# A change to a kernel

A Trainium2 kernel in raw Bass. Each change is traced through the code before it is run; then its result is given, and at the end why.

## The inputs

From the reference program:

~~~python
D_MODEL = 1024
BATCH = 1
SEQ = 512
DEPTH = 1
HEAD_DIM = 64
N_MOBA_HEADS = 6
N_FOX_HEADS = 6
CONV_CH = 256
MOBA_W = N_MOBA_HEADS * HEAD_DIM
FOX_W = N_FOX_HEADS * HEAD_DIM
MIX_W = MOBA_W + FOX_W + CONV_CH
SPLIT_SIZES = [MOBA_W, MOBA_W, MOBA_W, FOX_W, FOX_W, FOX_W, N_FOX_HEADS, CONV_CH, CONV_CH, CONV_CH]
IN_W = int(sum(SPLIT_SIZES))
SPLIT_IDX = [int(v) for v in np.cumsum(SPLIT_SIZES)[:-1]]
MOBA_BLOCK = 256
MOBA_TOPK = 3
MOBA_Q_CHUNK = 32
FOX_Q_BLOCK = 128
CONV_WIDTH = 3
REL_BUCKETS = 32
REL_MAX_DIST = 128
D_FF = -(-8 * D_MODEL // (3 * 256)) * 256
RMS_EPS = 1e-6
kernel_name = "hybrid_moba_fox_shortconv_block"
_drawn_inputs = setup_inputs
def setup_inputs(seed: int = 0) -> dict:
    key = jax.random.key(seed)
    ks = jax.random.split(key, 14)
    f32 = jnp.float32
    nrm = lambda k, shape, s: (jax.random.normal(k, shape, f32) * s).astype(f32)
    return {
        "x": nrm(ks[0], (BATCH, SEQ, D_MODEL), 1.0),
        "w_in": nrm(ks[1], (DEPTH, D_MODEL, IN_W), D_MODEL ** -0.5),
        "b_f": 2.0 + nrm(ks[2], (DEPTH, N_FOX_HEADS), 0.1),
        "conv_w": nrm(ks[3], (DEPTH, CONV_WIDTH, CONV_CH), CONV_WIDTH ** -0.5),
        "w_out": nrm(ks[4], (DEPTH, MIX_W, D_MODEL), MIX_W ** -0.5),
        "rel_bias": nrm(ks[5], (REL_BUCKETS, N_MOBA_HEADS), 0.5),
        "g_pre_mix": 1.0 + nrm(ks[6], (DEPTH, D_MODEL), 0.05),
        "g_post_mix": 1.0 + nrm(ks[7], (DEPTH, D_MODEL), 0.05),
        "g_pre_ffn": 1.0 + nrm(ks[8], (DEPTH, D_MODEL), 0.05),
        "g_post_ffn": 1.0 + nrm(ks[9], (DEPTH, D_MODEL), 0.05),
        "w_gate": nrm(ks[10], (DEPTH, D_MODEL, D_FF), D_MODEL ** -0.5),
        "w_up": nrm(ks[11], (DEPTH, D_MODEL, D_FF), D_MODEL ** -0.5),
        "w_down": nrm(ks[12], (DEPTH, D_FF, D_MODEL), D_FF ** -0.5),
    }
def setup_inputs(seed=0):
    import zlib
    import numpy as np
    out = dict(_drawn_inputs(seed))
    spreads = {}
    factors = {'b_f': 18.787}
    for name, (base, spread) in spreads.items():
        noise = np.random.default_rng([zlib.crc32(name.encode()), seed]).standard_normal(out[name].shape)
        drawn = base * np.exp(spread * noise) if base else spread * noise
        out[name] = __import__('jax').numpy.asarray(drawn.astype(out[name].dtype))
    for name, factor in factors.items():
        out[name] = (out[name] * factor).astype(out[name].dtype)
    return out
~~~

## The kernel

This version passes the check below. Parts that the changes do not touch are left out, as marked.

~~~python
from contextlib import ExitStack
import concourse.bass as bass
from concourse import mybir
ALU = mybir.AluOpType
ACT = mybir.ActivationFunctionType
F32 = mybir.dt.float32
F32R = mybir.dt.float32r
BF16 = mybir.dt.bfloat16
P = 128
SEQ = 512
D = 1024
TT = SEQ // P
KT = D // P
DH = 64
N_MOBA = 6
N_FOX = 6
# ... lines 17 to 20 left out
FT = D_FF // P
# ... lines 22 to 28 left out
LO_COL = 32
# ... lines 30 to 36 left out
DOWN_GROUPS = ((3, 5), (5, 7), (7, 9), (9, 11), (0, 2), (2, 3))
DG = len(DOWN_GROUPS)
# ... lines 39 to 47 left out
PLAIN = 2
SP_PAIRS = FT - PLAIN
LAST_Q = SP_PAIRS - 1
HALF = SEQ // 2
HK = KT // 2
A11, A12, A22, S1, S2, S3, S4 = range(7)
# ... lines 54 to 57 left out
SBANKS = ((0, 1, 4, 5), (2, 3, 6, 7))
PROJ = (0, 1)
SBANK = (2, 3)
TBANK = (4, 5)
OBANK = 6
VTBANK = 7
XT_BANKS = (2, 3, 4, 5, 6, 7, 2, 3)
WARM = (16, 1, 2, 0)
MIX_BANKS = (2, 0, 2, 0)
# ... lines 67 to 70 left out
F_GROUP = 3
# ... lines 72 to 76 left out
def slot_groups(u):
# ... lines 78 to 80 left out
    return unit_group(U_WOUT - 4 + slot) + 1 if isinstance(slot, int) else 0
# ... lines 82 to 88 left out
def finished(g):
    if g < 0:
        return []
    p, s = divmod(g, 8)
    if p < PAIRS - 1:
        return [group(p + 1, j) for j in range(3) if (8 * j + 7) // 3 == s]
    if p == PAIRS - 1:
        return [CONV_GROUP + m for m in range(6) if (8 * m + 7) // 6 == s]
    return []
def splits_at(g):
    if g < 0:
        return []
    p, s = divmod(g, 8)
    if p < PAIRS - 1:
        return [u for at, u in ((0, 3 * p + 5), (1, 3 * p + 6), (5, 3 * p + 7)) if at == s]
    return [3 * PAIRS + 2 + g - 8 * (PAIRS - 1)]
def hybrid_block(nc, x, w_in_units, w_f, b_f, conv_w, w_out, rel_bias, bucket_onehot, g_pre_mix, g_post_mix,
                 g_pre_ffn, g_post_ffn, w_gate_units, w_up_units, w_down, out):
    rel_rows = nc.dram_tensor("rel_rows", (N_MOBA, REL), F32, kind="Internal")
    cum_rows = nc.dram_tensor("cum_rows", (N_FOX, SEQ), F32, kind="Internal")
    x1_rows = nc.dram_tensor("x1_rows", (SEQ, D), F32, kind="Internal")
    with ExitStack() as ctx:
        def sem(name):
            return ctx.enter_context(nc.semaphore(name))
        base = (nc.sbuf_base + 63) // 64 * 64
        KB = 1024
        def at(name, offset, shape, dt=F32):
            return nc.alloc_sbuf_tensor_at(name, shape, dt, offset=base + offset)
        o = 0
        x_sb = at("x_sb", o, [P, TT, D])
# ... lines 119 to 124 stand in the diff
        cat_hi = at("cat_hi", o, [P, KT, SEQ], F32R)
        cat_lo = at("cat_lo", o + 16 * KB, [P, KT, SEQ], F32R)
        tok_hi = at("tok_hi", o, [P, 4, HK, HALF], F32R)
        tok_f = at("tok_f", o + 16 * KB, [P, 4, HK, HALF])
        tok_lo = at("tok_lo", o + 16 * KB, [P, 4, HK, HALF], F32R)
        o += 32 * KB
        raw = [at(f"raw{n}", o + 4 * KB * n, [P, KT, P]) for n in range(RAW)]; o += 4 * KB * RAW
        w_hi = [at(f"w_hi{n}", o + 8 * KB * n, [P, KT, P], F32R) for n in range(4)]
        w_lo = [at(f"w_lo{n}", o + 8 * KB * n + 4 * KB, [P, KT, P], F32R) for n in range(4)]; o += 32 * KB
        a = o
        v_hl = [at("v_hl0", a, [P, TT, 2, P], F32R), at("v_hl1", a + 56 * KB, [P, TT, 2, P], F32R)]
        o_sum = at("o_sum", a + 60 * KB, [P, SEQ])
        vT = at("vT", a + 6 * KB, [P, SEQ])
        logits = at("logits", a + 8 * KB, [P, 2, SEQ])
        probs = [at("probs0", a + 12 * KB, [P, SEQ]), at("probs1", a + 14 * KB, [P, SEQ])]
        pT_hi = at("pT_hi", a + 16 * KB, [P, TT, SEQ], F32R)
        pT_lo = at("pT_lo", a + 24 * KB, [P, TT, SEQ], F32R)
        xn = at("xn", a + 16 * KB, [P, TT, D])
        squares = at("squares", a, [P, D])
        q_hl, q_lh, k_hl = [None] * 2, [None] * 2, [None] * 2
        for s in range(2):
            q_hl[s] = at(f"q_hl{s}", a + (32 + 12 * s) * KB, [P, 2, SEQ], F32R)
            q_lh[s] = at(f"q_lh{s}", a + (36 + 12 * s) * KB, [P, 2, SEQ], F32R)
            k_hl[s] = at(f"k_hl{s}", a + (40 + 12 * s) * KB, [P, 2, SEQ], F32R)
        conv_c = at("conv_c", a + 32 * KB, [P, SEQ])
        conv_y = at("conv_y", a + 34 * KB, [P, SEQ])
        conv_o = at("conv_o", a + 36 * KB, [P, SEQ])
        conv_u = at("conv_u", a + 38 * KB, [P, 2 + SEQ])
# ... lines 153 to 163 left out
        silu_g = at("silu_g", a + 59 * KB, [P, 2, SEQ])
        form_hi = [at("form_hi0", 96 * KB, [P, 7, HK, P], F32R), at("form_hi1", 0, [P, 7, HK, P], F32R)]
        form_lo = [at("form_lo0", a + 44 * KB, [P, 7, HK, P], F32R), at("form_lo1", 112 * KB, [P, 7, HK, P], F32R)]
        sum_f = at("sum_f", a + 63 * KB, [P, 4, HK, P])
        down_x = at("down_x", 74 * KB, [P, DK, SEQ])
        down_y = at("down_y", 48 * KB, [P, DK, SEQ])
        down_s = at("down_s", 0, [P, DK, HALF])
        da_hi = [at("da_hi0", 96 * KB, [P, DK, HALF], F32R), at("da_hi1", 16 * KB, [P, DK, HALF], F32R)]
        da_lo = [at("da_lo0", a + 44 * KB, [P, DK, HALF], F32R), at("da_lo1", 27 * KB, [P, DK, HALF], F32R)]
# ... lines 173 to 211 left out
        bank = ctx.enter_context(nc.psum_tensor("bank", [P, 8, SEQ], F32))
# ... lines 213 to 277 left out
        silu_done = sem("silu_done")
        act_done = sem("act_done")
        down_in = {"x": [sem(f"down_x_in{g}") for g in range(DG)], "y": [sem(f"down_y_in{g}") for g in range(DG)]}
        down_added = {"x": [sem(f"down_x_added{g}") for g in range(DG)],
                      "y": [sem(f"down_y_added{g}") for g in range(DG)]}
        down_sum = sem("down_sum")
        da_hi_done = sem("da_hi_done")
        da_lo_done = sem("da_lo_done")
        dw_hi_done = sem("dw_hi_done")
        dw_lo_done = sem("dw_lo_done")
        dw_used = sem("dw_used")
        down_tile = sem("down_tile")
        kept = sem("kept")
        joined = sem("joined")
        u3_done = sem("u3_done")
        c_scaled = sem("c_scaled")
        half_sq_done = sem("half_sq_done")
        half_eps_done = sem("half_eps_done")
        half_scaled = sem("half_scaled")
        y_done = sem("y_done")
        x1_out = [sem(f"x1_out{t}") for t in range(TT)]
        x1_back = sem("x1_back")
        h2_f_done = sem("h2_f_done")
        tok_sum = sem("tok_sum")
        tok_hi_done = sem("tok_hi_done")
        tok_lo_done = sem("tok_lo_done")
        form_sum = sem("form_sum")
        form_rest_sum = sem("form_rest_sum")
        form_hi_done = sem("form_hi_done")
# ... lines 307 to 312 stand in the diff
            return {SQ1: t + 1, SQ2: TT + 2 * t + 1, SQ3: TT + 2 * t + 2, SQ4: 3 * TT + t + 1}[n]
        def down_block(f_half, n_half, g):
            k0, k1 = DOWN_GROUPS[g]
            return w_down[P * (DK * f_half + k0):P * (DK * f_half + k1),
                          SEQ * n_half:SEQ * (n_half + 1)].rearrange("(k p) n -> p k n", p=P)
        def down_raw(s):
            n, g = divmod(s, DG)
            which, by, count = DOWN_SOURCE[n]
            k0, k1 = DOWN_GROUPS[g]
            return ((down_x, down_y)[which == "y"][:, k0:k1, :], (down_in if by == "in" else down_added)[which][g],
                    16 * count)
        def down_form(n):
            first, second = slice(0, HALF), slice(HALF, SEQ)
            if n == 0:
                return act[:, 0:DK, first]
            if n == 1:
                return act[:, DK:FT, first]
            if n == 6:
                return act[:, DK:FT, second]
            return down_s[:, :, :]
        def raw_count(q):
            return 16 * ((U_GU + 2 * PLAIN + 2 * q) // RAW + 1)
        def halves_of(u):
            return raw[u][:, :, :].rearrange("p (h k) n -> p h k n", h=2)
        def split_slot(u):
            if U_WOUT <= u < U_GU:
                slot = WOUT_SLOT[u - U_WOUT]
                if isinstance(slot, int):
                    return w_hi[slot], w_lo[slot]
# ... lines 342 to 347 left out
        def _(sp):
# ... lines 349 to 369 left out
            for j in range(2 * PLAIN + 4):
                load(U_GU + j, unit((w_gate_units, w_up_units)[j % 2], j // 2), U_GU + j - RAW + 1)
            with sp.Fori(1, SP_PAIRS // 2) as i:
                for par in range(2):
                    sp.wait_ge(form_lo_done, i * 8 + 4 * (par - 1))
                    for n, w in enumerate((w_gate_units, w_up_units)):
                        load(U_GU + 2 * par + n,
                             w[bass.ds(i * 2 + (par + PLAIN), 1)].rearrange("o p (k n) -> (o p) k n", n=P))
            def load_down(which, f_half, n_half, g):
                k0, k1 = DOWN_GROUPS[g]
                dst = (down_x, down_y)[which == "y"]
                sp.dma_start(dst[:, k0:k1, :], down_block(f_half, n_half, g)).then_inc(down_in[which][g], 16)
            for g in range(DG):
                if g % 2 == 0 and g < 4:
                    sp.wait_ge(form_lo_done, 4 * (SP_PAIRS - 1 + g // 2))
                if g == 4:
                    sp.wait_ge(prod, 7 * SP_PAIRS)
# ... lines 387 to 406 left out
        def _(pool):
# ... lines 408 to 474 left out
            def token_sums():
                first, second = h2_f[1], h2_f[3]
                cols = slice(P, HALF)
                b11, b21 = first[:, 0:HK, :], first[:, HK:KT, :]
                b12, b22 = second[:, 0:HK, :], second[:, HK:KT, :]
# ... lines 480 to 488 left out
            def weight_sums(par, read):
# ... lines 490 to 492 left out
                a11 = gate[:, 0:HK, :]
                a21, a22 = up[:, 0:HK, :], up[:, HK:KT, :]
                nc.gpsimd.tensor_tensor(sum_f[:, 0, :, :], a21, a22, ALU.add).then_inc(form_sum, 1)
# ... lines 496 to 503 left out
            with pool.Fori(1, SP_PAIRS // 2) as i:
# ... lines 505 to 509 left out
            def add_down(which, f_half, n_half, n, g):
                k0, k1 = DOWN_GROUPS[g]
                dst = (down_x, down_y)[which == "y"]
                pool.wait_ge(dw_lo_done, DG * n + g + 1)
                pool.dma_start(dst[:, k0:k1, :], down_block(f_half, n_half, g), accum_op=ALU.add
# ... lines 515 to 525 left out
        def _(act_e):
            def split(u, value=None):
# ... lines 528 to 530 left out
                nc.scalar.copy(hi[:, :, :], raw[u % RAW][:, :, :]).then_inc(hi_done, 1)
# ... lines 532 to 543 left out
            for k in range(KT):
                act_e.wait_ge(xT_done, k + 1)
                nc.scalar.activation(hn_hi[:, k, :], bank[:, XT_BANKS[k], :], ACT.Copy,
# ... lines 547 to 552 left out
            nc.scalar.copy(wf_hl[:, :, 0:N_FOX], wf_raw[:, :, :]).then_inc(wf_hi_done, 1)
# ... lines 554 to 568 left out
            def evac_v(p):
# ... lines 570 to 572 left out
                nc.scalar.copy(v_hl[p % 2][:, :, :, 0:DH],
                               bank[:, VTBANK, :].rearrange("p (j h d) -> p j h d", j=TT, h=2)).then_inc(v_hi_done, 1)
            def evac_pT(g):
# ... lines 576 to 579 left out
                nc.scalar.copy(pT_hi[:, 0:i + 1, P * i:P * (i + 1)],
                               bank[:, TBANK[g % 2], 0:P * (i + 1)].rearrange("p (j q) -> p j q", q=P)
                               ).then_inc(pT_hi_done, 1)
            def evac_o_top(head):
# ... lines 584 to 586 left out
                nc.scalar.copy(o_top[:, :], bank[DH:P, OBANK, :]).then_inc(o_top_done, 1)
            def evac_o(p):
                act_e.wait_ge(o_summed, 2 * p + 2)
                nc.scalar.copy(cat_hi[:, p, :], o_sum[:, :]).then_inc(o_hi, 1)
# ... lines 591 to 600 left out
            for g in range(STEPS + 2):
# ... lines 602 to 632 left out
                if g - 8 * (PAIRS - 1) in conv_hi_at:
                    c = conv_hi_at[g - 8 * (PAIRS - 1)]
                    act_e.wait_ge(proj_read, CONV_GROUP + 3 * c + 3)
                    nc.scalar.copy(cat_hi[:, 6 + c, :], conv_o[:, :]).then_inc(conv_hi, 1)
# ... lines 637 to 645 left out
            def evac_h2(t):
                for b in range(2):
                    act_e.wait_ge(h2T_done, 2 * t + b + 1)
                    src = bank[:, TBANK[b], :].rearrange("p (k q) -> p k q", q=P)
                    nc.scalar.copy(hn_hi[:, 4 * b:4 * b + 4, P * t:P * (t + 1)], src).then_inc(h2_hi, 1)
                    if b == 0:
                        act_e.wait_ge(x1_out[t], 16)
                    nc.scalar.copy(h2_f[t][:, 4 * b:4 * b + 4, :], src).then_inc(h2_f_done, 1)
# ... lines 654 to 666 left out
            def silu(f, par):
                act_e.wait_ge(gate_done, f + 1)
                nc.scalar.activation(silu_g[:, par, :], bank[:, GU_BANKS[par][0], :], ACT.Silu).then_inc(silu_done, 1)
            def down_hi(s):
# ... lines 671 to 674 left out
                k0, k1 = DOWN_GROUPS[s % DG]
                nc.scalar.copy(dw_hi[s % DSLOTS][:, 0:k1 - k0, :], src).then_inc(dw_hi_done, 1)
            def down_form_hi(n):
                if n == 1:
                    act_e.wait_ge(act_done, FT)
                if 2 <= n <= 5:
                    act_e.wait_ge(down_sum, 2 * (n - 1))
                if n >= 2:
                    act_e.wait_ge(dw_used, DG * (n - 1))
                nc.scalar.copy(da_hi[n % 2][:, :, :], down_form(n)).then_inc(da_hi_done, 1)
            def keep(n, dst):
                b = DOWN_CHAIN[n][0]
                act_e.wait_ge(dw_used, DG * (n + 1))
                nc.scalar.copy(dst[:, :, :], bank[:, b:b + 2, :]).then_inc(kept, 1)
            def gate_hi(par, read, used):
                if used is not None:
                    act_e.wait_ge(prod, used)
                act_e.wait_ge(raw_in[2 * par], read)
                nc.scalar.copy(form_hi[par][:, A11:A12 + 1, :, :], halves_of(2 * par)).then_inc(form_hi_done, 1)
            def sum_hi(par, first, count):
                if first == S3:
                    act_e.wait_ge(form_sum, count)
                act_e.wait_ge(form_rest_sum, count - (first == S1))
                nc.scalar.copy(form_hi[par][:, first:first + 2, :, :], sum_f[:, first - S1:first - S1 + 2, :, :]
                               ).then_inc(form_hi_done, 1)
            def up_hi(par, read):
                act_e.wait_ge(raw_in[2 * par + 1], read)
                nc.scalar.copy(form_hi[par][:, A22, :, :], raw[2 * par + 1][:, HK:KT, :]).then_inc(form_hi_done, 1)
            def silu_second(q, par):
                act_e.wait_ge(post, q * 5 + (C12 + 1))
                nc.scalar.activation(silu_g[:, par, HALF:SEQ], sp_g2[:, :], ACT.Silu).then_inc(silu_done, 1)
            def keep_p1(q, par):
# ... lines 707 to 718 stand in the diff
                    gate_hi(par, read, None if isinstance(q, int) and q < 2 else (q - 1) * 7)
                if tail:
                    sum_hi(par, S1, q * 2 + 2)
                    sum_hi(par, S3, q * 2 + 2)
                    up_hi(par, read)
            forms(0, 0)
            act_e.wait_ge(tok_sum, 8)
            for n in (T2, T3, T1, T4):
                nc.scalar.copy(tok_hi[:, n, :, :], tok_f[:, n, :, :]).then_inc(tok_hi_done, 1)
            for f in range(PLAIN):
                silu(f, f)
            def turn(q, par):
                more = not isinstance(q, int) or q < LAST_Q
                if more:
                    if isinstance(q, int) and q == 0:
                        act_e.wait_ge(h2_lo, 2 * TT)
                        act_e.wait_ge(up_done, PLAIN)
                    forms(q + 1, 1 - par, tail=False)
                else:
                    act_e.wait_ge(prod, 7 * LAST_Q)
                if not isinstance(q, int) or q >= 1:
                    silu_second(q - 1, 1 - par)
                keep_p1(q, par)
                if more:
                    forms(q + 1, 1 - par, head=False)
                else:
                    down_form_hi(0)
                    act_e.wait_ge(form_lo_done, 4 * SP_PAIRS)
# ... lines 747 to 751 left out
            with act_e.Fori(1, SP_PAIRS // 2 - 1) as i:
                for par in range(2):
                    turn(i * 2 + par, par)
            for q in (LAST_Q - 1, LAST_Q):
                turn(q, q % 2)
            silu_second(LAST_Q, LAST_Q % 2)
            act_e.wait_ge(prod, 7 * SP_PAIRS)
# ... lines 759 to 799 left out
        def _(dve):
# ... lines 801 to 818 left out
            for k in range(KT):
                dve.wait_ge(hn_hi_done, k + 1)
                nc.vector.scalar_tensor_tensor(out=hn_lo[:, k, :], in0=bank[:, XT_BANKS[k], :],
                                               scalar=g_mix_c[:, k:k + 1], in1=hn_hi[:, k, :], op0=ALU.mult,
# ... lines 823 to 831 left out
            def conv_tail(G):
# ... lines 833 to 839 left out
                elif m == 1:
# ... lines 841 to 847 left out
                    for n, tap in enumerate((1, 0)):
                        dve.wait_ge(conv_step, 4 * c + 2 + n)
                        nc.vector.scalar_tensor_tensor(out=conv_y[:, :], in0=conv_u[:, tap:tap + SEQ],
                                                       scalar=conv_w_c[:, c, tap:tap + 1], in1=conv_y[:, :],
                                                       op0=ALU.mult, op1=ALU.add).then_inc(conv_step, 1)
# ... lines 853 to 857 left out
            def evac_lo(G):
# ... lines 859 to 870 left out
                else:
                    dst = (q_hl, k_hl)[j][p % 2]
                    dve.wait_ge(proj_hi, 2 * p + j + 1)
                    for h in range(2):
                        last = nc.vector.scalar_tensor_tensor(
# ... lines 876 to 878 left out
            def forget_z():
                dve.wait_ge(proj_done, F_GROUP + 1)
                f_bank = PROJ[F_GROUP % 2]
                nc.vector.tensor_scalar(f_z[:, :], bank[0:N_FOX, f_bank, :], bf_c[:, :], None, ALU.add
                                        ).then_inc(f_z_part, 1)
                dve.wait_ge(f_z_part, 1)
                nc.vector.tensor_tensor(f_z[:, :], bank[LO_COL:LO_COL + N_FOX, f_bank, :], f_z[:, :], ALU.add
# ... lines 886 to 909 left out
            def sum_o(head):
# ... lines 911 to 914 left out
                nc.vector.tensor_tensor(o_sum[DH * h:DH * (h + 1), :], bank[0:DH, OBANK, :], o_top[:, :],
                                        ALU.add).then_inc(o_summed, 1)
# ... lines 917 to 926 left out
            for g in range(STEPS + 3):
# ... lines 928 to 932 left out
                if g < STEPS:
# ... lines 934 to 945 left out
                    nc.vector.tensor_tensor_reduce(
                        out=logits[:, g % 2, 0:n], in0=bank[:, SBANK[g % 2], 0:n], in1=bias_ap,
                        scale=-1.0, scalar=3.0e38, op0=ALU.add, op1=ALU.min,
# ... lines 949 to 985 left out
            def evac_h2(t):
                for b in range(2):
                    dve.wait_ge(h2_f_done, 2 * t + b + 1)
                    nc.vector.tensor_tensor(hn_lo[:, 4 * b:4 * b + 4, P * t:P * (t + 1)],
                                            h2_f[t][:, 4 * b:4 * b + 4, :],
                                            hn_hi[:, 4 * b:4 * b + 4, P * t:P * (t + 1)], ALU.subtract
                                            ).then_inc(h2_lo, 1)
            def token_sum(m):
                cols = slice(0, P)
                b11, b21 = h2_f[0][:, 0:HK, :], h2_f[0][:, HK:KT, :]
                b12, b22 = h2_f[2][:, 0:HK, :], h2_f[2][:, HK:KT, :]
# ... lines 997 to 1004 left out
            for t in range(TT):
# ... lines 1006 to 1024 left out
                nc.vector.tensor_tensor(x_sb[:, t, :], x_sb[:, t, :], y, ALU.add).then_inc(x1_done, 1)
# ... lines 1026 to 1035 left out
            def gated(f):
                dve.wait_ge(silu_done, f + 1)
                dve.wait_ge(up_done, f + 1)
                nc.vector.tensor_tensor(act[:, f, :], bank[:, GU_BANKS[f][1], :], silu_g[:, f, :], ALU.mult
                                        ).then_inc(act_done, 1)
            def form_rest(q, par, part):
                dve.wait_ge(form_hi_done, q * 4 + (part + 1))
                if part == H1:
                    src, sl = halves_of(2 * par), slice(A11, A12 + 1)
                elif part == H2:
                    src, sl = halves_of(2 * par + 1)[:, 1:2, :, :], slice(A22, A22 + 1)
                else:
                    first = S1 if part == H3A else S3
                    src, sl = sum_f[:, first - S1:first - S1 + 2, :, :], slice(first, first + 2)
                nc.vector.tensor_tensor(form_lo[par][:, sl, :, :], src, form_hi[par][:, sl, :, :], ALU.subtract
                                        ).then_inc(form_lo_done, 1)
            def second_sum(q, par):
                dve.wait_ge(form_sum, q * 2 + 1)
                nc.vector.tensor_tensor(sum_f[:, 1, :, :], sum_f[:, 0, :, :], raw[2 * par][:, 0:HK, :], ALU.subtract
                                        ).then_inc(form_rest_sum, 1)
            def fourth_sum(q, par):
                dve.wait_ge(raw_in[2 * par], raw_count(q) if isinstance(q, int) else
                            q * 8 + (raw_count(par) - 8 * par))
                dve.wait_ge(form_rest_sum, q * 2 + 1)
                nc.vector.tensor_tensor(sum_f[:, 3, :, :], raw[2 * par][:, HK:KT, :], sum_f[:, 1, :, :], ALU.subtract
                                        ).then_inc(form_rest_sum, 1)
            def gate_second(q, par):
                dve.wait_ge(prod, q * 7 + (P3 + 1))
                dve.wait_ge(post, q * 5 + (V6 + 1))
                if not isinstance(q, int) or q >= 1:
                    dve.wait_ge(silu_done, q * 2 + PLAIN)
                nc.vector.tensor_tensor(sp_g2[:, :], bank[:, SBANKS[par][3], 0:HALF], sp_v6[:, :], ALU.add
                                        ).then_inc(post, 1)
            def product_of(q, par):
                dve.wait_ge(post, q * 5 + (C21 + 1))
                dve.wait_ge(silu_done, q * 2 + (PLAIN + 2))
# ... lines 1072 to 1079 stand in the diff
            def sum_v67(q, par):
                dve.wait_ge(prod, q * 7 + (P7 + 1))
                dve.wait_ge(post, q * 5 + (V6 + 1))
                nc.vector.tensor_tensor(sp_v67[:, :], bank[:, SBANKS[par][2], 0:HALF], sp_v6[:, :], ALU.add
                                        ).then_inc(post, 1)
            def up_second(q, par):
                dve.wait_ge(prod, q * 7 + (P5 + 1))
                dve.wait_ge(post, q * 5 + (V67 + 1))
                nc.vector.tensor_tensor(up_sb[:, par, HALF:SEQ], bank[:, SBANKS[par][3], 0:HALF], sp_v67[:, :],
                                        ALU.add).then_inc(post, 1)
            def up_first(q, par):
                dve.wait_ge(prod, q * 7 + (P4 + 1))
                nc.vector.tensor_tensor(up_sb[:, par, 0:HALF], bank[:, SBANKS[par][2], 0:HALF], sp_v6[:, :],
                                        ALU.add).then_inc(post, 1)
            def down_lo(s):
                k0, k1 = DOWN_GROUPS[s % DG]
                src, _, _ = down_raw(s)
                dve.wait_ge(dw_hi_done, s + 1)
                nc.vector.tensor_tensor(dw_lo[s % DSLOTS][:, 0:k1 - k0, :], src, dw_hi[s % DSLOTS][:, 0:k1 - k0, :],
                                        ALU.subtract).then_inc(dw_lo_done, 1)
            def down_form_lo(n, part):
                k = DOWN_PARTS[part]
                dve.wait_ge(da_hi_done, n + 1)
                nc.vector.tensor_tensor(da_lo[n % 2][:, k, :], down_form(n)[:, k, :], da_hi[n % 2][:, k, :],
                                        ALU.subtract).then_inc(da_lo_done, 1)
            def down_sums(n, part):
                k = DOWN_PARTS[part]
                a11, a12 = act[:, 0:DK, 0:HALF], act[:, DK:FT, 0:HALF]
                a21, a22 = act[:, 0:DK, HALF:SEQ], act[:, DK:FT, HALF:SEQ]
# ... lines 1109 to 1113 left out
                in0, in1, op = {2: (a21, a22, ALU.subtract), 3: (down_s[:, :, :], a11, ALU.subtract),
                                4: (down_s[:, :, :], a12, ALU.add), 5: (a11, a21, ALU.subtract)}[n]
                nc.vector.tensor_tensor(down_s[:, k, :], in0[:, k, :], in1[:, k, :], op).then_inc(down_sum, 1)
            def join(n, dst, from_bank_first, op, kept_no):
                b = DOWN_CHAIN[n][0]
                dve.wait_ge(dw_used, DG * (n + 1))
                dve.wait_ge(kept, kept_no)
                for t in range(2):
                    pair_in = bank[:, b + t, :], dst[:, t, :]
                    in0, in1 = pair_in if from_bank_first else pair_in[::-1]
                    last = nc.vector.tensor_tensor(dst[:, t, :], in0, in1, op)
                last.then_inc(joined, 1)
            second_sum(0, 0)
            form_rest(0, 0, H1)
            fourth_sum(0, 0)
            for part in (H3A, H3B, H2):
                form_rest(0, 0, part)
            for m, n in enumerate((T2, T3, T1, T4)):
                dve.wait_ge(tok_hi_done, m + 1)
                nc.vector.tensor_tensor(tok_lo[:, n, :, :], tok_f[:, n, :, :], tok_hi[:, n, :, :], ALU.subtract
                                        ).then_inc(tok_lo_done, 1)
            for f in range(PLAIN):
                gated(f)
            def turn(q, par):
                more = not isinstance(q, int) or q < LAST_Q
                before = not isinstance(q, int) or q >= 1
                if before:
                    gate_second(q - 1, 1 - par)
                if more:
                    second_sum(q + 1, 1 - par)
                    form_rest(q + 1, 1 - par, H1)
# ... lines 1145 to 1150 stand in the diff
                else:
                    down_form_lo(0, 0)
                sum_v67(q, par)
                if more:
                    form_rest(q + 1, 1 - par, H3B)
                else:
                    down_form_lo(0, 1)
                up_second(q, par)
                if more:
# ... lines 1160 to 1165 stand in the diff
            for q in range(2):
                turn(q, q)
            with dve.Fori(1, SP_PAIRS // 2 - 1) as i:
                for par in range(2):
                    turn(i * 2 + par, par)
            for q in (LAST_Q - 1, LAST_Q):
                turn(q, q % 2)
            gate_second(LAST_Q, LAST_Q % 2)
            product_of(LAST_Q, LAST_Q % 2)
            for s in range(2, 6 * DG + 2):
                n, g = divmod(s, DG)
                down_lo(s)
                if g in (1, 2) and 2 <= n + 1 <= 5:
                    down_sums(n + 1, g - 1)
                if g in (4, 5) and s < 6 * DG:
                    down_form_lo(n + 1, g - 4)
                if g == 4:
                    if n == 2:
                        join(1, c11, True, ALU.add, 1)
                    if n == 5:
                        join(4, c12, True, ALU.subtract, 3)
            for t in range(2):
                if t == 0:
                    dve.wait_ge(u3_done, 1)
                else:
                    dve.wait_ge(dw_used, DG * 6)
                nc.vector.tensor_tensor(c22[:, t, :], c22[:, t, :], bank[:, A_BANK + t, :], ALU.subtract
                                        ).then_inc(joined, 1)
# ... lines 1194 to 1206 left out
            for t in range(2):
                inverse_std(SQ4, t)
                for h, c in enumerate((c11, c12)):
                    nc.vector.scalar_tensor_tensor(out=c[:, t, :], in0=c[:, t, :], scalar=rstd[:, SQ4, t:t + 1],
                                                   in1=x1_sb[:, t, SEQ * h:SEQ * (h + 1)], op0=ALU.mult, op1=ALU.add
                                                   ).then_inc(y_done, 1)
            for t in range(2):
# ... lines 1214 to 1218 left out
                for h, c in ((1, c22), (0, c21)):
                    nc.vector.scalar_tensor_tensor(out=c[:, t, :], in0=c[:, t, :], scalar=rstd[:, SQ4, 2 + t:3 + t],
                                                   in1=x1_sb[:, 2 + t, SEQ * h:SEQ * (h + 1)], op0=ALU.mult,
                                                   op1=ALU.add).then_inc(y_done, 1)
        @block.tensor
        def _(pe):
            def product(out_ap, st, mv, first, last):
                (sh, sl), (mh, ml) = st, mv
                nc.tensor.matmul(out_ap, sh, mh, start=first, stop=False)
                nc.tensor.matmul(out_ap, sh, ml, start=False, stop=False)
                return nc.tensor.matmul(out_ap, sl, mh, start=False, stop=last)
# ... lines 1230 to 1239 left out
            for t in range(TT):
                warm(t, WARM[t])
                pe.wait_ge(xn_done, t + 1)
                for k in range(6):
                    mm = nc.tensor.transpose(bank[:, XT_BANKS[k], P * t:P * (t + 1)],
                                             xn[:, t, P * k:P * (k + 1)], ident[:, :])
                    if t == TT - 1:
                        mm.then_inc(xT_done, 1)
                if t == 1:
                    relative_rows()
            def proj_step(G, u, k):
# ... lines 1251 to 1255 left out
                mm = product(bank[:, PROJ[G % 2], :], (hi[:, k, :], lo[:, k, :]), (hn_hi[:, k, :], hn_lo[:, k, :]),
                             k == 0, k == KT - 1)
                if k == KT - 1:
                    mm.then_inc(proj_done, 1)
            def pass_of(j, ks, weight, part, first=False, last=False):
                for k in ks:
                    mm = nc.tensor.matmul(bank[:, PROJ[j], :], weight[j][:, k, :], part[:, k, :],
                                          start=first and k == ks[0], stop=last and k == ks[-1])
                return mm
# ... lines 1265 to 1267 left out
            for k in early:
                pe.wait_ge(hn_hi_done, k + 1)
                pass_of(0, [k], w_hi, hn_hi, first=k == 0)
                if k >= 1:
                    pe.wait_ge(hn_lo_done, k)
                    pass_of(0, [k - 1], w_hi, hn_lo)
                if 1 <= k <= 2:
                    for t in range(TT):
                        mm = nc.tensor.transpose(bank[:, XT_BANKS[5 + k], P * t:P * (t + 1)],
                                                 xn[:, t, P * (5 + k):P * (6 + k)], ident[:, :])
                    mm.then_inc(xT_done, 1)
            pe.wait_ge(hn_lo_done, KT // 2)
            pass_of(0, [early[-1]], w_hi, hn_lo)
            pe.wait_ge(hi_done, 2)
            pass_of(1, early, w_hi, hn_hi, first=True)
            pass_of(1, early, w_hi, hn_lo)
            pe.wait_ge(lo_done, 1)
            pass_of(0, early, w_lo, hn_hi)
            for k in late:
                pe.wait_ge(hn_hi_done, k + 1)
                pass_of(0, [k], w_hi, hn_hi)
                pass_of(0, [k], w_lo, hn_hi)
                pass_of(1, [k], w_hi, hn_hi)
            for k in late:
                pe.wait_ge(hn_lo_done, k + 1)
                mm = pass_of(0, [k], w_hi, hn_lo, last=k == KT - 1)
            mm.then_inc(proj_done, 1)
            pass_of(1, late, w_hi, hn_lo)
            pe.wait_ge(lo_done, 2)
            pass_of(1, range(KT), w_lo, hn_hi, last=True).then_inc(proj_done, 1)
# ... lines 1298 to 1301 left out
            for k in range(KT):
                for part in (hn_hi, hn_lo):
                    mm = nc.tensor.matmul(bank[0:LO_COL + N_FOX, PROJ[F_GROUP % 2], :], wf_hl[:, k, :], part[:, k, :],
                                          start=k == 0 and part is hn_hi, stop=k == KT - 1 and part is hn_lo)
            mm.then_inc(proj_done, 1)
            def logits_step(g):
# ... lines 1308 to 1318 left out
                nc.tensor.matmul(bank[:, b, 0:n], q_hl[p % 2][:, h, q], k_ap, start=True, stop=False,
                                 skip_group_check=True)
                mm = nc.tensor.matmul(bank[:, b, 0:n], q_lh[p % 2][:, h, q], k_ap, start=False,
                                      stop=True, skip_group_check=True)
                mm.then_inc(s_done, 1)
            def transpose_step(g):
# ... lines 1325 to 1328 left out
                for j in range(i + 1):
                    mm = nc.tensor.transpose(bank[:, TBANK[g % 2], P * j:P * (j + 1)],
                                             probs[g % 3][:, P * j:P * (j + 1)], ident[:, :])
                mm.then_inc(t_done, 1)
            def pv(head):
# ... lines 1334 to 1338 left out
                for j in range(TT):
                    for part in (pT_hi, pT_lo):
                        mm = nc.tensor.matmul(bank[:, OBANK, P * j:SEQ], v_hl[p % 2][:, j, h, :],
                                              part[:, j, P * j:SEQ], start=j == 0 and part is pT_hi,
                                              stop=j == TT - 1 and part is pT_lo, skip_group_check=True)
                mm.then_inc(pv_done, 1)
            def v_tokens(p):
# ... lines 1346 to 1348 left out
                for j in range(TT):
                    mm = nc.tensor.transpose(bank[:, VTBANK, P * j:P * (j + 1)], vT[:, P * j:P * (j + 1)],
                                             ident[:, :])
                mm.then_inc(vT_done, 1)
            def mix_part(t, n):
# ... lines 1354 to 1361 left out
                for h in range(2):
                    c = slice(4 * h, 4 * h + 4)
                    mm = product(bank[:, MIX_BANKS[t] + h, :],
# ... lines 1365 to 1367 left out
                if t == TT - 1 and n < 7:
                    mm.then_inc(mix_unit_used, 1)
                if n == KT - 1:
                    mm.then_inc(mix_done, 1)
# ... lines 1372 to 1392 left out
            def h2_tokens(t):
                pe.wait_ge(h2_done, t + 1)
                for b in range(2):
# ... lines 1396 to 1399 left out
                    for k in range(4 * b, 4 * b + 4):
                        mm = nc.tensor.transpose(bank[:, TBANK[b], P * (k % 4):P * (k % 4 + 1)],
                                                 mix_y[:, t % 2, P * k:P * (k + 1)], ident[:, :])
                    mm.then_inc(h2T_done, 1)
# ... lines 1404 to 1412 left out
            def ff_half(slot, b, tokens):
                for k in range(KT):
                    mm = product(bank[:, b, tokens], (slot[0][:, k, :], slot[1][:, k, :]),
                                 (hn_hi[:, k, tokens], hn_lo[:, k, tokens]), k == 0, k == KT - 1)
                return mm
            pe.wait_ge(lo_done, U_GU + 2)
            pe.wait_ge(h2_lo, 2 * (TT - 1))
            pe.wait_ge(o_lo, PAIRS)
            pe.wait_ge(v_lo_done, PAIRS)
            early, late, every = slice(0, SEQ - P), slice(SEQ - P, SEQ), slice(0, SEQ)
            g0, u0 = split_slot(U_GU), split_slot(U_GU + 1)
            g1, u1 = split_slot(U_GU + 2), split_slot(U_GU + 3)
            ff_half(g0, GU_BANKS[0][0], early)
            ff_half(u0, GU_BANKS[0][1], early)
            h2_tokens(TT - 1)
            pe.wait_ge(mix_normed, 3)
            pe.wait_ge(lo_done, U_GU + 3)
            ff_half(g1, GU_BANKS[1][0], early)
            pe.wait_ge(h2_lo, 2 * TT)
            ff_half(g0, GU_BANKS[0][0], late).then_inc(gate_done, 1)
            ff_half(u0, GU_BANKS[0][1], late).then_inc(up_done, 1)
            ff_half(g1, GU_BANKS[1][0], late).then_inc(gate_done, 1)
            pe.wait_ge(lo_done, U_GU + 4)
            ff_half(u1, GU_BANKS[1][1], every).then_inc(up_done, 1)
            def block_product(bank_no, par, form, mv, first):
                for k in range(HK):
                    st = form_hi[par][:, form, k, :], form_lo[par][:, form, k, :]
                    (sh, sl), (mh, ml) = st, mv(k)
                    out_ap = bank[:, bank_no, 0:HALF]
                    nc.tensor.matmul(out_ap, sh, mh, start=first and k == 0, stop=False, skip_group_check=True)
# ... lines 1443 to 1450 stand in the diff
                first_pair = isinstance(q, int) and q == 0
# ... lines 1452 to 1463 stand in the diff
                block_product(b_bank, par, S2, tokens(T2), True)
                if first_pair:
                    pe.wait_ge(tok_lo_done, 2)
                block_product(d_bank, par, S3, tokens(T3), True)
# ... lines 1468 to 1475 stand in the diff
                pe.wait_ge(post, q * 5 + (V67 + 1))
                block_product(d_bank, par, A22, tokens(T4), False)
                pe.wait_ge(post, q * 5 + (C22 + 1))
                block_product(c_bank, par, S4, direct(HK, HALF), False)
            for q in range(2):
                pair(q, q)
            with pe.Fori(1, SP_PAIRS // 2) as i:
                for par in range(2):
                    pair(i * 2 + par, par)
            def down_mm(n, k, slot, j, t, first, last):
                b = DOWN_CHAIN[n][0]
                (sh, sl), (mh, ml) = (da_hi[n % 2], da_lo[n % 2]), (dw_hi[slot], dw_lo[slot])
                tokens_of = slice(P * t, P * (t + 1))
                out_ap = bank[:, b + t, :]
                nc.tensor.matmul(out_ap, sh[:, k, tokens_of], mh[:, j, :], start=first and DOWN_CHAIN[n][1],
                                 stop=False, skip_group_check=True)
                nc.tensor.matmul(out_ap, sh[:, k, tokens_of], ml[:, j, :], start=False, stop=False,
                                 skip_group_check=True)
                return nc.tensor.matmul(out_ap, sl[:, k, tokens_of], mh[:, j, :], start=False, stop=last,
                                        skip_group_check=True)
            def down_group(n, g, ts):
                s = DG * n + g
                k0, k1 = DOWN_GROUPS[g]
                for k in range(k0, k1):
# ... lines 1500 to 1511 stand in the diff
                for g in range(DG if n < 5 else DG - 2):
                    pe.wait_ge(dw_lo_done, DG * n + g + 1)
                    down_group(n, g, range(2)).then_inc(dw_used, 1)
            pe.wait_ge(dw_lo_done, DG * 6)
            for g in (DG - 2, DG - 1):
                mm = down_group(5, g, (0,))
            mm.then_inc(u3_done, 1)
            for g in (DG - 2, DG - 1):
                down_group(5, g, (1,)).then_inc(dw_used, 1)
            pe.wait_ge(da_lo_done, 2 * DOWN_PRODUCTS)
            pe.wait_ge(dw_lo_done, DG * 6 + 2)
            for t in range(2):
                pe.wait_ge(joined, 3 + t)
                for g in range(TAIL_GROUP):
                    mm = down_group(6, g, (t,))
                    if t == 1:
                        mm.then_inc(dw_used, 1)
            for t in range(2):
                for g in range(TAIL_GROUP, DG):
                    if t == 0:
                        pe.wait_ge(dw_lo_done, DG * 6 + g + 1)
                    mm = down_group(6, g, (t,))
                mm.then_inc(down_tile, 1)
def bucket_table():
    import math
    import numpy as np
    dist = np.maximum(np.arange(REL) - (P - 1), 0)
    exact = BUCKETS // 2
# ... lines 1540 to 1587 left out
~~~

## The check

Each version is built for the chip and then run in the instruction-level simulator with its race detector on. The run must end, and the outputs must be finite and agree with the reference within bounds. A version can fail by a data race, a semaphore race, a deadlock, NaN or inf, wrong values, a read of memory that it has not written, or a refusal by the build. The simulator fills memory that was never written with NaN and refuses most reads of bytes that still belong to an earlier tile. The race detector takes semaphore waits and drains, with what follows from them, as order. Queue order serves between TensorE's matmuls and transposes, except in the row-tile case below; on another engine it does not order a compute instruction's write after an earlier compute instruction's read, whatever the distance. It also counts as data races, when nothing orders them, two engines on one PSUM bank and 32-partition quadrant, reads included; two matmuls from different row tiles of one tiling mode into one bank and quadrant; and two Pool instructions in which different Q7 cores both read or both write the same 16 partitions, the cores being counted from each operand's start partition. A wait on an engine's compute instruction covers its earlier compute instructions. Most reads of SBUF or PSUM bytes last written under another tensor's name are refused, padding included.

## Change 1, to the kernel above

~~~diff
--- before.py
+++ after.py
@@ -119,6 +119,8 @@
         h2_f = [at(f"h2_f{t}", o + 4 * KB * t, [P, KT, P]) for t in range(TT)]; o += 16 * KB
         hn_hi = at("hn_hi", o, [P, KT, SEQ], F32R)
         hn_lo = at("hn_lo", o + 16 * KB, [P, KT, SEQ], F32R)
+        hn_hl = at("hn_hl", o, [P, 2, KT, SEQ], F32R)
+        sp_c11 = at("sp_c11", o + 17 * KB, [P, HALF])
         sp_s1, sp_v6, sp_v67, sp_g2 = (at(name, o + (2 * k + 1) * KB, [P, HALF])
                                        for k, name in enumerate(("sp_s1", "sp_v6", "sp_v67", "sp_g2")))
         o += 32 * KB
@@ -307,6 +309,9 @@
         form_lo_done = sem("form_lo_done")
         prod = sem("prod")
         s1_done = sem("s1_done")
+        p1_done = sem("p1_done")
+        c11_kept = sem("c11_kept")
+        c11_done = sem("c11_done")
         post = sem("post")
         SQ1, SQ2, SQ3, SQ4 = range(4)
         def norm_no(n, t):
@@ -707,12 +712,15 @@
                 act_e.wait_ge(prod, q * 7 + (P1 + 1))
                 if not isinstance(q, int) or q >= 1:
                     act_e.wait_ge(post, q * 5 + (V6 + 1 - 5))
-                nc.scalar.copy(sp_s1[:, :], bank[:, SBANKS[par][0], 0:HALF]).then_inc(s1_done, 1)
+                nc.scalar.copy(sp_s1[:, :], bank[:, SBANKS[par][0], HALF:SEQ]).then_inc(s1_done, 1)
             def silu_first(q, par):
                 act_e.wait_ge(prod, q * 7 + (P2 + 1))
+                if not isinstance(q, int) or q >= 1:
+                    act_e.wait_ge(silu_done, q * 2 + (PLAIN - 1))
+                nc.scalar.copy(sp_c11[:, :], bank[:, SBANKS[par][0], HALF:SEQ]).then_inc(c11_kept, 1)
+                act_e.wait_ge(c11_done, q + 1)
                 act_e.wait_ge(act_done, q + 1)
-                nc.scalar.activation(silu_g[:, par, 0:HALF], bank[:, SBANKS[par][0], 0:HALF], ACT.Silu
-                                     ).then_inc(silu_done, 1)
+                nc.scalar.activation(silu_g[:, par, 0:HALF], sp_c11[:, :], ACT.Silu).then_inc(silu_done, 1)
             def forms(q, par, head=True, tail=True):
                 read = raw_count(q) if isinstance(q, int) else q * 8 + (raw_count(par) - 8 * par)
                 if head:
@@ -1072,8 +1080,16 @@
                 dst = act[:, q + PLAIN, :] if isinstance(q, int) else \
                     act[:, bass.ds(q + PLAIN, 1), :].rearrange("p o n -> p (o n)")
                 nc.vector.tensor_tensor(dst, up_sb[:, par, :], silu_g[:, par, :], ALU.mult).then_inc(act_done, 1)
+            def sum_p1(q, par):
+                dve.wait_ge(s1_done, q + 1)
+                nc.vector.tensor_tensor(sp_s1[:, :], bank[:, SBANKS[par][0], 0:HALF], sp_s1[:, :], ALU.add
+                                        ).then_inc(p1_done, 1)
+            def sum_c11(q, par):
+                dve.wait_ge(c11_kept, q + 1)
+                nc.vector.tensor_tensor(sp_c11[:, :], bank[:, SBANKS[par][0], 0:HALF], sp_c11[:, :], ALU.add
+                                        ).then_inc(c11_done, 1)
             def sum_v6(q, par):
-                dve.wait_ge(s1_done, q + 1)
+                dve.wait_ge(p1_done, q + 1)
                 dve.wait_ge(prod, q * 7 + (P6 + 1))
                 nc.vector.tensor_tensor(sp_v6[:, :], bank[:, SBANKS[par][1], 0:HALF], sp_s1[:, :], ALU.add
                                         ).then_inc(post, 1)
@@ -1145,6 +1161,7 @@
                     fourth_sum(q + 1, 1 - par)
                 if before:
                     product_of(q - 1, 1 - par)
+                sum_p1(q, par)
                 sum_v6(q, par)
                 if more:
                     form_rest(q + 1, 1 - par, H3A)
@@ -1160,6 +1177,7 @@
                     form_rest(q + 1, 1 - par, H2)
                 else:
                     down_lo(0)
+                sum_c11(q, par)
                 up_first(q, par)
                 if not more:
                     down_lo(1)
@@ -1443,8 +1461,19 @@
                     nc.tensor.matmul(out_ap, sh, ml, start=False, stop=False, skip_group_check=True)
                     mm = nc.tensor.matmul(out_ap, sl, mh, start=False, stop=k == HK - 1, skip_group_check=True)
                 mm.then_inc(prod, 1)
+            def wide_product(bank_no, par, form, mv, first):
+                for k in range(HK):
+                    mh, m_hl = mv(k)
+                    nc.tensor.matmul(bank[:, bank_no, :].rearrange("p (two n) -> p two n", two=2),
+                                     form_hi[par][:, form, k, :], m_hl, start=first and k == 0, stop=False,
+                                     skip_group_check=True)
+                    mm = nc.tensor.matmul(bank[:, bank_no, 0:HALF], form_lo[par][:, form, k, :], mh, start=False,
+                                          stop=k == HK - 1, skip_group_check=True)
+                mm.then_inc(prod, 1)
             def direct(k0, c0):
                 return lambda k: (hn_hi[:, k0 + k, c0:c0 + HALF], hn_lo[:, k0 + k, c0:c0 + HALF])
+            def direct_wide(k0, c0):
+                return lambda k: (hn_hi[:, k0 + k, c0:c0 + HALF], hn_hl[:, :, k0 + k, c0:c0 + HALF])
             def tokens(n):
                 return lambda k: (tok_hi[:, n, k, :], tok_lo[:, n, k, :])
             def pair(q, par):
@@ -1452,12 +1481,13 @@
                 a_bank, b_bank, c_bank, d_bank = (SBANKS[par][n] for n in (0, 1, 3, 2))
                 pe.wait_ge(form_lo_done, q * 4 + (H1 + 1))
                 if not first_pair:
-                    pe.wait_ge(silu_done, q * 2 + (PLAIN - 3))
+                    if not isinstance(q, int):
+                        pe.wait_ge(c11_done, q - 1)
                     if isinstance(q, int) and q == 1:
                         pe.wait_ge(act_done, PLAIN)
                     else:
                         pe.wait_ge(post, q * 5 - 5)
-                block_product(a_bank, par, A11, direct(0, 0), True)
+                wide_product(a_bank, par, A11, direct_wide(0, 0), True)
                 pe.wait_ge(form_lo_done, q * 4 + (H3B + 1))
                 if first_pair:
                     pe.wait_ge(tok_lo_done, 1)
@@ -1468,8 +1498,8 @@
                 if first_pair:
                     pe.wait_ge(tok_lo_done, 3)
                 block_product(c_bank, par, S1, tokens(T1), True)
-                pe.wait_ge(s1_done, q + 1)
-                block_product(a_bank, par, A12, direct(HK, 0), False)
+                pe.wait_ge(p1_done, q + 1)
+                wide_product(a_bank, par, A12, direct_wide(HK, 0), False)
                 pe.wait_ge(form_lo_done, q * 4 + (H2 + 1))
                 if first_pair:
                     pe.wait_ge(tok_lo_done, 4)
@@ -1500,12 +1530,12 @@
                     for t in ts:
                         mm = down_mm(n, k, s % DSLOTS, k - k0, t, g == 0 and k == k0, g == DG - 1 and k == k1 - 1)
                 return mm
-            pe.wait_ge(silu_done, 2 * LAST_Q + PLAIN - 1)
+            pe.wait_ge(c11_done, LAST_Q)
             pe.wait_ge(post, 5 * LAST_Q)
             for n in range(DOWN_PRODUCTS - 1):
                 pe.wait_ge(da_lo_done, 2 * (n + 1))
                 if n == 1:
-                    pe.wait_ge(silu_done, 2 * LAST_Q + PLAIN + 1)
+                    pe.wait_ge(c11_done, SP_PAIRS)
                     pe.wait_ge(post, 5 * SP_PAIRS)
                 if 3 <= n <= 5:
                     pe.wait_ge(kept, n - 2)
~~~

### Trace

1. Hunks in diff order.
- Allocation: `hn_hl` at `o`, [P, 2, KT, SEQ] F32R; `sp_c11` at `o + 17 * KB`, [P, HALF].
- Semaphores: `p1_done`, `c11_kept`, `c11_done`.
- ScalarE: `keep_p1` copies columns HALF:SEQ of bank a. `silu_first` copies that half to `sp_c11`, waits for the VectorE sum, then applies Silu from `sp_c11`.
- VectorE: `sum_p1` and `sum_c11` add the two halves of bank a; `sum_v6` waits on `p1_done`. Two calls go into `turn`.
- TensorE: `wide_product` and `direct_wide` for A11 and A12; the waits in `pair` change from `silu_done`/`s1_done` to `c11_done`/`p1_done`.
- Down phase: two `silu_done` waits become `c11_done` waits.

2. Addresses. One [P, 8, 512] fp32 tensor takes 16 KiB per partition. `hn_hi` spans o to o+16K and `hn_lo` spans o+16K to o+32K. `hn_hl` spans the same 32 KiB, so index 0 of its second dim is `hn_hi` and index 1 is `hn_lo`. `sp_c11` covers o+17K to o+18K, which is `hn_lo` k=0, columns 256..511. After the plain units, the direct operands are k 0..3 columns 0..255 (A11), k 4..7 columns 0..255 (A12) and k 4..7 columns 256..511 (S4). None of them includes that 1 KiB, so `sp_c11` does not damage data still in use. No total grows.

3. Does the first write of `sp_c11` race with the plain matmuls that read `hn_lo`? The copy waits for `prod >= P2 + 1`, an increment from a TensorE instruction later than the plain units. A wait on an engine's compute instruction covers its earlier compute instructions. Closed.

4. Arithmetic of `wide_product`. The moving operand `m_hl` is [P, 2, 256], 512 columns, and the output is one whole 2 KiB bank viewed as (2, 256), within the one-bank limit. Columns 0:256 get sh*mh and columns 256:512 get sh*ml. The second matmul adds sl*mh into 0:HALF. At k=0 start=True covers the whole bank, so both halves begin afresh; later matmuls accumulate. A12 with first=False accumulates onto both halves, so after P2 the halves sum to P1+P2. The sums in `sum_p1` and `sum_c11` are therefore the intended values.

5. Bank a between engines. `keep_p1` reads after `prod >= 7q + P1 + 1`. `sum_p1` waits `s1_done >= q+1`, and TensorE resumes A12 after `p1_done >= q+1`. Then `silu_first` copies after P2, and `sum_c11` waits `c11_kept >= q+1`. Each VectorE add has one PSUM input and one SBUF input, as a VectorE instruction may. ScalarE and VectorE never share the bank without order. For q=2, bank a of q=0 is reused after `c11_done >= 1`, exactly the sum of q=0; for q=16, `c11_done >= 15` covers q=14. For q=1 the banks are the plain ones of the other parity, and `act_done >= PLAIN` follows both `silu_done` and the up reads. These close.

6. Reuse of the small buffers. `sp_s1` is rewritten at q after `post >= 5q + V6 - 4`, after `sum_v6` of q-1 has read it. `sum_v6` reads VectorE's own in-place result behind `p1_done >= q+1`. `sp_c11` is rewritten at q≥1 after `silu_done >= 2q + 1`: two plain silus plus two per pair make number 2q+1 the first-half silu of q-1. Silu then reads after `c11_done >= q+1`, the VectorE completion. Each write after read has its own wait.

7. Could the new round trip lock? VectorE in turn q reaches `sum_c11(q)` after `form_rest(q+1, H2)`, which needs ScalarE's `up_hi`, issued in `forms(q+1, tail)`. The P2 product needs `p1_done`, given by `sum_p1(q)` earlier in the same turn. `silu_first` also needs `act_done >= q+1`, already reached. No printed cycle appears. The exact place of `silu_first` against `down_hi(0)` in the last turn is in left-out lines 747 to 751, so that edge cannot be checked.

8. Down phase. Bank a of the second-to-last pair is free at `c11_done >= LAST_Q`, and that of the last at `c11_done >= SP_PAIRS`. In each case the last reader of the bank is now `sum_c11`, so the new waits name the right instruction.

9. Who writes the bytes of `hn_hl`, and under which name? The printed writers are `nc.scalar.copy(hn_hi[:, 4 * b:4 * b + 4, ...], src)` and `nc.vector.tensor_tensor(hn_lo[:, 4 * b:4 * b + 4, ...], ...)` in the two `evac_h2` functions. No line of the diff writes `hn_hl`. Its only use is the read `hn_hl[:, :, k0 + k, c0:c0 + HALF]` in `direct_wide`. The allocation uses the string "hn_hl", a separate tensor, and not a view of another tensor. The check refuses most reads of bytes last written under another tensor's name.

10. Is there a printed precedent that reads one name after writing another? `tok_f` and `tok_lo` share bytes, yet `tok_f` is read by the instruction that writes `tok_lo`, and TensorE afterwards reads `tok_lo` under its own name. `cat_hi` and `tok_hi` share bytes, and `tok_hi` is written before it is read. `sp_s1` lies inside `hn_hi` and is written by `keep_p1` before any read. None of these reads across names. The suspicion in step 9 stands.

11. When is it met? At `pair(0, 0)`, `wide_product(a_bank, par, A11, direct_wide(0, 0), True)`, k=0: the first matmul reads `hn_hl[:, :, 0, 0:256]`, bytes o to o+1K last written as `hn_hi` and o+16K to o+17K last written as `hn_lo`. The waits before it (`form_lo_done >= H1 + 1` and the plain phase) are unchanged, so execution arrives there. It is the first changed instruction to run, before `sum_p1` or `silu_first`.

12. Weighing. Ordering, bank sharing, sums and buffer reuse close on the printed waits. The moving operand under the name `hn_hl` has no writer and holds other tensors' data on every schedule, at the first A11 matmul. The forecast is a refused read there; the unseen place of `silu_first` is only a possible and later risk.

Verdict before the run: it reads memory that it has not written, or goes out of bounds (chance of passing: 9 in 100).

### Result

The version read memory that it had not written, or went out of bounds.

~~~text
RuntimeError: Attempt to read data for sbuf tensor hn_hl_56 (id: 13) accessed memory that's potentially conflicting with
  - hn_hi_54 (line 116, 
~~~

## Trying a fix

Steps 9 and 11 found this fault: the message refuses a read of `hn_hl_56` (id 13) over bytes of `hn_hi_54`, allocated through line 116, and is cut there. A repair needs one tensor with both halves as its views, since the wide read spans both.

~~~diff
--- before.py
+++ after.py
@@ -118,7 +118,7 @@
         x_sb = at("x_sb", o, [P, TT, D])
         h2_f = [at(f"h2_f{t}", o + 4 * KB * t, [P, KT, P]) for t in range(TT)]; o += 16 * KB
-        hn_hi = at("hn_hi", o, [P, KT, SEQ], F32R)
-        hn_lo = at("hn_lo", o + 16 * KB, [P, KT, SEQ], F32R)
         hn_hl = at("hn_hl", o, [P, 2, KT, SEQ], F32R)
+        hn_hi = hn_hl[:, 0, :, :]
+        hn_lo = hn_hl[:, 1, :, :]
         sp_c11 = at("sp_c11", o + 17 * KB, [P, HALF])
         sp_s1, sp_v6, sp_v67, sp_g2 = (at(name, o + (2 * k + 1) * KB, [P, HALF])
~~~

Writers and readers of both halves now share the name `hn_hl` at unchanged addresses, and slicing a view is already done in `down_form(n)[:, k, :]`. From pair 1 on, the gap between the two halves of each wide read holds `sp_s1` and its neighbours; a check by span instead of exact bytes would refuse it. Left-out uses of `hn_hi` and the place of `silu_first` in the last turn are smaller risks. A pass is likelier than not. Chance of passing: 77 in 100.

The patched version passed the check.

The run confirms, in the simulator and not on a chip, that one allocation with two views ends the refusal. No address, value or wait changes, so the patch only quiets the check; it gives up neither overlap nor part of the change. The forecast's "each wide read holds `sp_s1` and its neighbours" is false: only k=0 spans `sp_s1`, and the A12 reads span none of those four, only `sp_c11`.

## Why change 1 failed

The rule is in the check's text: most reads of bytes last written under another tensor's name are refused, whatever the addresses. Before the change each half was written and read under its own name, which kept these reads legal. By the address arithmetic in the code, the failing read would fetch the intended bytes on a chip, after the same waits as in the patched version; no chip run is shown.

The trace in hindsight. The forecast was right, decided by steps 9 and 11.

Step 9 is false in one detail. It says "The printed writers are" the two in the `evac_h2` functions; the code also prints `nc.scalar.activation(hn_hi[:, k, :]` and a `scalar_tensor_tensor` with `out=hn_lo[:, k, :]`. These use the same two names, so the finding holds.

Step 5 says for q=1 "the banks are the plain ones"; `GU_BANKS` is defined in left-out lines, so this was a guess. Step 7 marked its own unseen placement of `silu_first`. The patched version keeps those waits and settles both doubts for the simulator. The counts in steps 2, 5 and 6 recompute.

To carry over. When a change adds a tensor at an occupied offset to read two adjacent tensors as one operand, check that the writers use that tensor or views of it; equal addresses do not satisfy this simulator's ownership check.
